# A change to a kernel

A Trainium2 kernel in raw Bass. Each change is traced through the code before it is run; then its result is given, and at the end why.

## The inputs

From the reference program:

~~~python
D_MODEL = 2048
BATCH = 1
SEQ = 256
DEPTH = 1
DEC_BATCH = 8
DEC_SEQ = 8
PAST_LEN = 256
PAGE_SIZE = 128
F32 = jnp.float32
N_META = 16
RMS_EPS = 1e-6
M_H = 4
M_DK = 128
M_DV = 256
M_CHUNK = 64
F_BIAS_INIT = 3.0
A_H = 8
A_DH = 128
IDX_H = 16
IDX_D = 64
TOPK_MAX = 256
Q_BLOCK = 128
REL_BUCKETS = 32
REL_MAX_DIST = 128
PEER_H = 8
PEER_DQ = 256
N_KEYS = 128
N_EXPERTS = N_KEYS * N_KEYS
PEER_TOPK = 16
PEER_BLOCK = 128
IN_SPLITS = (M_H * M_DK, M_H * M_DK, M_H * M_DV, M_H * M_DV, M_H, M_H,
             A_H * A_DH, A_H * A_DH, A_H * A_DH, IDX_H * IDX_D, IDX_D, IDX_H)
P_IN = sum(IN_SPLITS)
MIX = M_H * M_DV + A_H * A_DH
kernel_name = 'mlstm_dsa_peer_hybrid_step'
_drawn_inputs = setup_inputs
def setup_inputs(seed: int = 0) -> dict:
    key = jax.random.key(seed)
    ks = jax.random.split(key, 24)
    n_pages = PAST_LEN // PAGE_SIZE
    n_used = DEC_BATCH * n_pages
    n_pool = n_used + max(1, n_used // 4)
    def nrm(k, shape, s):
        return jax.random.normal(k, shape, F32) * s
    page_table = jax.random.permutation(ks[8], n_pool)[:n_used].reshape(DEC_BATCH, n_pages).astype(jnp.int32)
    return {
        'x_prompt': nrm(ks[0], (BATCH, SEQ, D_MODEL), 1.0),
        'x_sample': nrm(ks[1], (DEC_BATCH, DEC_SEQ, D_MODEL), 1.0),
        'cache_k': nrm(ks[2], (DEPTH, n_pool, PAGE_SIZE, A_H, A_DH), 1.0),
        'cache_v': nrm(ks[3], (DEPTH, n_pool, PAGE_SIZE, A_H, A_DH), 1.0),
        'cache_kidx': nrm(ks[4], (DEPTH, n_pool, PAGE_SIZE, IDX_D), 1.0),
        'state_C': nrm(ks[5], (DEPTH, DEC_BATCH, M_H, M_DK, M_DV), 0.1),
        'state_n': nrm(ks[6], (DEPTH, DEC_BATCH, M_H, M_DK), 0.1),
        'state_m': nrm(ks[7], (DEPTH, DEC_BATCH, M_H), 1.0),
        'page_table': page_table,
        'meta_tokens': nrm(ks[9], (N_META, D_MODEL), 1.0),
        'rel_bias': nrm(ks[10], (REL_BUCKETS, A_H), 0.5),
        'final_norm_g': 1.0 + nrm(ks[11], (D_MODEL,), 0.02),
        'norm1_g': 1.0 + nrm(ks[12], (DEPTH, D_MODEL), 0.02),
        'w_in': nrm(ks[13], (DEPTH, D_MODEL, P_IN), D_MODEL ** -0.5),
        'b_i': nrm(ks[14], (DEPTH, M_H), 0.1),
        'b_f': F_BIAS_INIT + nrm(ks[15], (DEPTH, M_H), 0.1),
        'mh_norm_g': 1.0 + nrm(ks[16], (DEPTH, M_H * M_DV), 0.02),
        'w_out': nrm(ks[17], (DEPTH, MIX, D_MODEL), MIX ** -0.5),
        'norm2_g': 1.0 + nrm(ks[18], (DEPTH, D_MODEL), 0.02),
        'peer_wq': nrm(ks[19], (DEPTH, D_MODEL, PEER_H * PEER_DQ), D_MODEL ** -0.5),
        'peer_k1': nrm(ks[20], (DEPTH, PEER_H, N_KEYS, PEER_DQ // 2), (PEER_DQ // 2) ** -0.5),
        'peer_k2': nrm(ks[21], (DEPTH, PEER_H, N_KEYS, PEER_DQ // 2), (PEER_DQ // 2) ** -0.5),
        'peer_u': nrm(ks[22], (DEPTH, N_EXPERTS, D_MODEL), D_MODEL ** -0.5),
        'peer_v': nrm(ks[23], (DEPTH, N_EXPERTS, D_MODEL), PEER_H ** -0.5),
    }
def setup_inputs(seed=0):
    import zlib
    import numpy as np
    out = dict(_drawn_inputs(seed))
    spreads = {}
    factors = {'final_norm_g': 8.423, 'b_f': 8.0, 'mh_norm_g': 3.107, 'norm2_g': 3.274}
    for name, (base, spread) in spreads.items():
        noise = np.random.default_rng([zlib.crc32(name.encode()), seed]).standard_normal(out[name].shape)
        drawn = base * np.exp(spread * noise) if base else spread * noise
        out[name] = __import__('jax').numpy.asarray(drawn.astype(out[name].dtype))
    for name, factor in factors.items():
        out[name] = (out[name] * factor).astype(out[name].dtype)
    return out
~~~

## The kernel

This version passes the check below. Parts that the changes do not touch are left out, as marked.

~~~python
from contextlib import ExitStack
import numpy as np
import concourse.bass as bass
from concourse import mybir
ALU = mybir.AluOpType
ACT = mybir.ActivationFunctionType
F32 = mybir.dt.float32
I32 = mybir.dt.int32
U32 = mybir.dt.uint32
FR = mybir.dt.float32r
AX_X = mybir.AxisListType.X
P = 128
D = 2048
KC = D // P
META, SEQ, SB, ST = 16, 256, 8, 8
TP = META + SEQ
TS = SB * ST
# ... lines 18 to 20 left out
AH, DH = 8, 128
# ... lines 22 to 26 left out
NK = 128
PH, PK = 8, 16
# ... lines 29 to 35 left out
J_MQ, J_MK, J_MV, J_MO, J_AQ, J_AK, J_AV, J_IQ = 0, 4, 8, 16, 24, 32, 40, 48
# ... lines 37 to 44 left out
NG, ND, NW, NF, NH = 4, 4, 6, 6, 4
# ... lines 46 to 59 left out
def constants():
# ... lines 61 to 80 left out
    out["flip"] = np.eye(P)[::-1]
    out["flip_t"] = np.kron(np.eye(AH), np.eye(ST)[::-1])
    out["bucket_hot"] = np.arange(BUCKETS)[:, None] == bucket_of(271 - np.arange(RW))[None]
    at, packed, col = {}, [], 0
    for name, a in out.items():
        at[name] = (col, a.shape)
# ... lines 87 to 89 left out
def plan_jobs():
    jobs = []
    for i in range(3):
        jobs += [("x", i, q) for q in range(KC // 4)]
    early = [(key, n % 8) for n, key in enumerate(jobs)] + [(("gcols",), 4), (("bias", 0), 5), (("bias", 1), 6)] + [(("bt", h), 4 + h % 4) for h in range(AH)]
    jobs = [("natki",)]
    jobs += [("nat", i, q) for i in range(4) for q in range(7)]
    jobs += [("cols",), ("wcol",), ("n0",), ("bs",)]
    for h in range(MH):
        jobs += [("mR", h)] + [("mS", h, j) for j in range(3)]
        jobs += [("sR", h), ("sW", h), ("sS", h)]
        jobs += [("mN", h, 0), ("mN", h, 1), ("mC", h), ("sN", h), ("mT", h, 0), ("mT", h, 1)]
        for b in range(SB):
            jobs += [("sC", h, b), ("ix", *divmod(SB * h + b, IH))]
        jobs += [("sT", h)]
    jobs += [("nout",)]
    for i in range(2):
        jobs += [("wrep",)] if i else []
        for h in range(AH + 3):
            jobs += [("aL", i, h)] if h < AH else []
            jobs += [("sI", h)] if h < SB and i else []
            jobs += [("aP", i, h - 2)] if 2 <= h < AH + 2 else []
            jobs += [("sScore",)] if h == AH and i else []
            jobs += [("aO", i, h - 3)] if h >= 3 else []
    jobs = early + [(key, n % 8) for n, key in enumerate(jobs)]
    lane = 0
    for q in range(SB + 2):
        for key, at_ in (("sL", q), ("sP", q - 1)):
            if 0 <= at_ < SB:
# ... lines 119 to 130 stand in the diff
    for n, (key, b) in enumerate(jobs):
        order[key], home[key], turn[key] = n, b, used[b]
        used[b] += 1
    return order, home, turn
def build(nc, a, o, consts, const_at):
# ... lines 136 to 138 left out
    def at(name, offset, shape, dt=F32):
        return nc.alloc_sbuf_tensor_at(name, shape, dt, offset=base + offset, align_bytes=4)
# ... lines 141 to 146 left out
    COLS = [P, P, TS]
# ... lines 148 to 152 left out
    def full_read(eng, n):
        part, k = n // KC, n % KC
        if k == KC - 1:
            take(eng, (("wo", "wq")[part], 0, 3))
        else:
            eng.wait_ge(S["wk_used"], (KC - 1) * part + k + 1)
    def tail_sync(sp, out):
        def full_rows(w, part, rows_=range(KC)):
            for k in rows_:
                n = KC * part + k
                if n >= NF:
                    full_read(sp, n - NF)
                sp.dma_start(wf[n % NF][:], w[P * k:P * k + P, :]).then_inc(wf_in[n % NF], 16)
        def weight_rows(w, part):
            for row in range(2 * KC):
                r = 2 * KC * (part - 2) + row
# ... lines 169 to 171 left out
                else:
                    last = r - NW
                    if last % KC == KC - 1:
                        take(sp, (("wo", "wq")[last // (2 * KC)], 2, 2 * (last // KC % 2) + 1))
                    else:
                        sp.wait_ge(S["wk_used"], 2 * (KC - 1) + last - last // KC + 1)
                sp.dma_start(wk[r % NW][:], w[P * k:P * k + P, HD * f:HD * f + HD]).then_inc(wk_in[r % NW], 16)
        def broadcast(dst, src, done):
            sp.dma_start(dst[:], bass.AP(tensor=src.tensor, offset=src.offset, ap=[[0, P], [1, D]])).then_inc(S[done], 16)
        sp.wait_ge(S["iqz_done"], 1)
# ... lines 182 to 189 stand in the diff
        full_rows(a["peer_wq"][0], 1, range(KC // 2))
        sp.dma_start(kT12[:], a["keys"].rearrange("d (n k) -> d n k", n=2 * PH)).then_inc(S["keys_in"], 16)
        full_rows(a["peer_wq"][0], 1, range(KC // 2, KC))
        take(sp, ("wq", 0, 3))
        sp.dma_start(h1[1][:], xp[P:2 * P]).then_inc(S["xr_in"], 16)
        for n in range(2):
            sp.dma_start(h1[2][TS * n:TS * n + TS, :], xs).then_inc(S["xr_in"], 16)
# ... lines 197 to 211 stand in the diff
                for d in range(4):
                    pe.matmul(accs[t][d][0:w, :], ident[:, 0:w], h1[t][:, 512 * d:512 * d + 512], start=True, stop=False, skip_group_check=True)
            pe.wait_ge(S["diag_done"], r + 1)
            pe.wait_ge(row_in[r % NG], 16 * (r // NG + 1))
            for d in range(4):
# ... lines 217 to 240 stand in the diff
                for k in range(KC):
                    r = 2 * KC * (part - 2) + KC * f + k
                    pe.wait_ge(wk_in[r % NW], 16 * (r // NW + 1))
                    for n in range(2):
                        for d in range(2):
                            mm = pe.matmul(outs[n][d][:], lhs[n][:, k, :], wk[r % NW][:, 512 * d:512 * d + 512], start=(k == 0), stop=(k == KC - 1))
                            if k == KC - 1:
                                close(mm)
                    if k < KC - 1:
                        mm.then_inc(S["wk_used"], 1)
                    beside()
        def project(g, beside):
            tiles = ((0,), (1, 2))[g]
            if g:
                pe.wait_ge(S["mix_dup"], 1)
            product(2 * g, (mixB, mix2), beside)
            for _ in range(3):
                beside()
            for t in tiles:
                for q in range(4):
                    b = open_bank(("xt", t, q))
                    pe.wait_ge(S["x2n_done"], 4 * t + q + 1)
                    for n in range(4):
                        mm = flip(b[:, n * P:(n + 1) * P], x2n[t][:, (4 * q + n) * P:(4 * q + n + 1) * P], P)
# ... lines 265 to 289 stand in the diff
            point[0] += 1
            while done[0] < rounds_by(point[0]) - 1:
                add_rows(done[0])
                done[0] += 1
        project(1, beside)
# ... lines 295 to 297 left out
    def weight_high(act, n):
        act.wait_ge(wf_in[n % NF], 16 * (n // NF + 1))
        if n >= NH:
            full_read(act, n - NH)
        nc.scalar.copy(wfh[n % NH][:], wf[n % NF][:]).then_inc(S["wk_hi"], 1)
    def weight_low(dve, n):
        dve.wait_ge(S["wk_hi"], n + 1)
        nc.vector.tensor_tensor(wfl[n % NF][:], wf[n % NF][:], wfh[n % NH][:].bitcast(F32), ALU.subtract).then_inc(S["wk_lo"], 1)
    def tail_scalar(act, link):
# ... lines 307 to 309 left out
        def row_squares(t):
            w = COLS[t]
            act.wait_ge(S["acc_done"], FIRST[t] + ROUNDS[t])
            for d in range(4):
                ins = nc.scalar.activation(h1[t][0:w, 512 * d:512 * d + 512], accs[t][d][0:w, :], ACT.Square, accum_out=ssq[0:w, d:d + 1])
            ins.then_inc(S["sums_sq"], 1)
        def row_root(t):
            w = COLS[t]
            act.wait_ge(S["sums_ms"], t + 1)
            nc.scalar.activation(ssq[0:w, 0:1], ssq[0:w, 0:1], ACT.Sqrt).then_inc(S["sums_rms"], 1)
# ... lines 320 to 327 left out
        def evacuate(key, dst):
            b = take(act, key)
            give(nc.scalar.copy(dst, b[:] if len(dst.shape) == 2 else b[:].rearrange("p (n w) -> p n w", n=4)), key)
        def project(g, beside):
            tiles = ((0,), (1, 2))[g]
            def squares_of(t, d):
                evacuated(act, ("wo", t, d))
# ... lines 335 to 343 stand in the diff
                for f in range(2):
                    for _ in range(KC):
                        beside()
                    for t in tiles:
                        for d in range(2):
                            ins = squares_of(t, 2 * f + d)
                ins.then_inc(S["norm_sq"], 1)
            beside()
            act.wait_ge(S["norm_ms"], g + 1)
            for t in tiles:
                ins = nc.scalar.activation(nst[t][:, 4:5], nst[t][:, 4:5], ACT.Sqrt)
            ins.then_inc(S["norm_rms"], 1)
            beside()
            beside()
            for t in tiles:
                for q in range(4):
                    if g:
                        evacuate(("xt", t, q), x2T[t][:, 4 * q:4 * q + 4, :])
                    else:
                        b = take(act, ("xt", 0, q))
                        nc.scalar.copy(lh[:, 4 * q:4 * q + 4, :], b[:].rearrange("p (n w) -> p n w", n=4)).then_inc(S["lhs_hi"], 1)
                    if q % 2:
                        beside()
# ... lines 367 to 374 stand in the diff
                        beside()
                    if f == 0:
                        act.wait_ge(S["e_done"], PH)
                    for t in tiles:
                        for d in range(2 * f, 2 * f + 2):
                            evacuate(("wq", t, d), qqn[t][:, 512 * d:512 * d + 512])
            beside()
            for t in tiles:
                for q, what in ((0, "qt"), (1, "qt"), (0, "pS"), (2, "qt"), (1, "pS"), (3, "qt"), (2, "pS"), (3, "pS")):
                    evacuate((what, t, q), (x2T if what == "qt" else sc)[t][:, 4 * q:4 * q + 4, :])
                    if what == "pS":
                        beside()
# ... lines 387 to 392 left out
        def beside():
            point[0] += 1
            while done[0] < min(rounds_by(point[0]), TOTAL):
                one_gelu(done[0])
                done[0] += 1
            if point[0] in gate_at:
                exp_gate(*gate_at[point[0]])
# ... lines 400 to 408 stand in the diff
            ids = expert2 if t == 2 else expert[t]
            for j in range(ROUNDS[t]):
                r = FIRST[t] + j
# ... lines 412 to 417 left out
    def tail_vector(dve, link):
# ... lines 419 to 427 left out
        def key_of(n):
            link(nc.vector.tensor_tensor(equal[:], rows3(placef[:, n, :]), cols3(iota[:, 0:PK]), ALU.is_equal))
            link(nc.vector.tensor_tensor(equal[:], equal[:], cols3(bestf[:, n, :]), ALU.mult))
            link(nc.vector.tensor_reduce(slot[:, n, :], equal[:], AX_X, ALU.add))
        def head_step(t, h, u):
            if u < 2:
                if h % 2 == 0 and u == 0:
                    evacuated(dve, ("pS", t, h // 2))
                top_pair(best[:, u, :], besti[:, u, :], sc[t][:, 2 * h + u, :])
                next_pair(best[:, u, :], besti[:, u, :], sc[t][:, 2 * h + u, :])
            elif u == 2:
                link(nc.vector.tensor_tensor(cand[:].rearrange("p (k j) -> p k j", k=PK), rows3(best[:, 0, :]), cols3(best[:, 1, :]), ALU.add))
                link(nc.vector.tensor_copy(bestf[:], besti[:]))
                top_pair(sums, pair, cand[:])
            elif u == 3:
# ... lines 443 to 447 left out
            elif u == 4:
                key_of(0)
            else:
                key_of(1)
                nc.vector.scalar_tensor_tensor(expert[t][:, PK * h:PK * h + PK], slot[:, 0, :], float(NK), slot[:, 1, :], ALU.mult, ALU.add).then_inc(S["e_done"], 1)
# ... lines 453 to 455 left out
        def halves():
            dve.wait_ge(S["e_done"], PH * 3)
            flat = gate[2][:].rearrange("p h k -> p (h k)")
            for n in range(2):
                half = slice(TS * n, TS * n + TS)
# ... lines 461 to 463 left out
        def diagonal(r):
            t, j = tile_of(r)
            weight = gate[t][:].rearrange("p h k -> p (h k)") if t < 2 else gate2[:]
            src = ident if t < 2 else ident2[:]
# ... lines 468 to 470 left out
            nc.vector.tensor_scalar(diag[r % ND][:, 0:COLS[t]], src, dots[t % 2][:, j:j + 1], weight[:, j:j + 1], ALU.mult, ALU.mult).then_inc(S["diag_done"], 1)
        def row_mean(t):
            w = COLS[t]
            dve.wait_ge(S["sums_sq"], t + 1)
            link(nc.vector.tensor_reduce(yst[0:w, 0:1], ssq[0:w, 0:4], AX_X, ALU.add))
            nc.vector.tensor_scalar(ssq[0:w, 0:1], yst[0:w, 0:1], 1.0 / D, EPS, ALU.mult, ALU.add).then_inc(S["sums_ms"], 1)
        def row_out(t):
            w = COLS[t]
            dve.wait_ge(S["sums_rms"], t + 1)
            link(nc.vector.reciprocal(yst[0:w, 1:2], ssq[0:w, 0:1]))
            dve.wait_ge(S["gf_in"], 16)
# ... lines 482 to 488 stand in the diff
            u = rows_in[r % NG][:, 0:D]
            nc.vector.tensor_tensor_reduce(u, u, x2n[t][:], 1.0, 0.0, ALU.mult, ALU.add, dots[t % 2][:, j:j + 1]).then_inc(S["dot_done"], 1)
        def row_work(r):
# ... lines 492 to 496 left out
        def project(g, beside):
            tiles = ((0,), (1, 2))[g]
            def add_input(t, d):
                part = slice(512 * d, 512 * d + 512)
# ... lines 501 to 511 stand in the diff
                    for _ in range(KC):
                        beside()
                    for t in tiles:
                        for d in range(2):
                            add_input(t, 2 * f + d)
            beside()
            dve.wait_ge(S["norm_sq"], g + 1)
            for t in tiles:
                link(nc.vector.tensor_reduce(nst[t][:, 5:6], nst[t][:, 0:4], AX_X, ALU.add))
                ins = nc.vector.tensor_scalar(nst[t][:, 4:5], nst[t][:, 5:6], 1.0 / D, EPS, ALU.mult, ALU.add)
            ins.then_inc(S["norm_ms"], 1)
            beside()
            dve.wait_ge(S["norm_rms"], g + 1)
            dve.wait_ge(S["g2_in"], 16)
            for t in tiles:
                link(nc.vector.reciprocal(nst[t][:, 5:6], nst[t][:, 4:5]))
                for q in range(4):
                    part = slice(512 * q, 512 * q + 512)
                    nc.vector.scalar_tensor_tensor(x2n[t][:, part], h1[t][:, part], nst[t][:, 5:6], g2[:, part], ALU.mult, ALU.mult).then_inc(S["x2n_done"], 1)
            if g == 0:
                for q in range(4):
                    b = take(dve, ("xt", 0, q))
# ... lines 534 to 549 stand in the diff
            head_step(0, 0, u)
        point, done = [0], [0]
        left = [(0, h, u) for h in range(1, PH) for u in range(HSTEPS)]
        def beside():
            point[0] += 1
            last = min(rounds_by(point[0]), TOTAL)
            step = True
            while done[0] < last or step:
                r, done[0] = done[0], min(done[0] + 1, last)
                if r < last:
                    one_dot(r)
                if done[0] == last:
                    if left:
                        head_step(*left.pop(0))
                    step = False
                if r < last:
                    diagonal(r)
                    row_work(r)
        project(1, beside)
        for t in (1, 2):
            left += [(t, h, u) for h in range(PH) for u in range(HSTEPS)]
            while left:
                beside()
            if t == 2:
                halves()
        while done[0] < TOTAL:
            beside()
        row_mean(2)
        row_out(2)
    with ctx:
        NC0 = 3 * P
        c0 = at("c0", 0, [P, NC0])
        ident, ones, iota = c0[:, 0:P], c0[:, P:2 * P], c0[:, 2 * P:3 * P]
        gcol = at("gcol", 1536, [P, 56])
        rms1 = at("rms1", 5888, [P, 6])
        small = 7232
        PR = 29696
        CH = T * 4
        projT = at("projT", PR, [P, NJ, T])
        xnat = at("xnat", PR, [P, 3, D])
        WR = PR + NJ * CH
        wring = [at(f"wring{s}", WR + s * 16384, [P, KC, LD]) for s in range(2)]
        mixA, mixB = [at(f"mix{n}", WR + 33024 + 8192 * n, [P, KC, P]) for n in range(2)]
        mixC = at("mixC", WR + 33024 + 16384, [P, KC, TS])
        mix = (mixA, mixB, mixC)
        NR = WR + 33024 + KC * CH
        mv_nat = at("mv_nat", NR, [P, 4, MH, DV + 1])
        av_nat = at("av_nat", NR + 16448, [P, 4, AH * DH])
# ... lines 598 to 676 left out
        vpage = [at(f"vpage{s}", o_, [P, 2, AH * DH]) for s, o_ in enumerate((PR, PR + 8192, SI))]
# ... lines 678 to 681 left out
        SW = PR + J_AQ * CH
        scoreS = at("scoreS", 134432, [TS, KS])
        keepS = at("keepS", TS0 + 4352, [TS, KS])
        biasS = at("biasS", 133376, [AH * ST, KS])
# ... lines 686 to 692 stand in the diff
        wk = [at(f"wk{n}", 100352 + 4096 * n, [P, HD]) for n in range(NW)]
        full_at = [100352 + 8192 * n for n in range(3)] + [62464 + 8192 * n for n in range(3)]
        wf = [at(f"wf{n}", o_, [P, D]) for n, o_ in enumerate(full_at)]
        wfl = [at(f"wfl{n}", o_, [P, D], FR) for n, o_ in enumerate(full_at)]
        wfh = [at(f"wfh{n}", o_, [P, D], FR) for n, o_ in enumerate((46080, 54272, 29696, 37888))]
        lh = at("lh", 16640, [P, KC, P], FR)
        ll = at("ll", 176384, [P, KC, P], FR)
        TK = 124928
# ... lines 701 to 713 left out
        nst = [at(f"nst{n}", TK + 3072 + 32 * n, [P, 8]) for n in range(3)]
        ident2 = at("ident2", TK + 3168, [P, TS])
        gf = at("gf", WR + 33024, [P, D])
        mix2 = at("mix2", 128512, [P, KC, P])
        x2n = [at(f"x2n{n}", 154368 + 8192 * n, [P, D]) for n in range(3)]
        x2T = [at(f"x2T{n}", o_, [P, KC, P]) for n, o_ in enumerate((178944, WR + 33024 + 8192, 128512))]
        qqn = [at(f"qqn{n}", o_, [P, D]) for n, o_ in enumerate((187136, 178944, 187136))]
        sc = [at(f"sc{n}", o_, [P, 2 * PH, NK]) for n, o_ in enumerate((187136, 178944, 187136))]
        kT12 = at("kT12", 195328, [P, 2 * PH, NK])
# ... lines 723 to 733 left out
        S = {n: sem(n) for n in (
            "const_in", "ki_sent", "v_sent", "m_sent", "nsa_done", "small_in", "x_in0", "x_in1", "x_in2", "g1_in", "mean_done", "rms_done",
# ... lines 736 to 742 left out
            "best_done", "gate_exp", "e_done", "wk_used", "wk_hi", "wk_lo", "lhs_hi", "lhs_lo", "xr_in", "g2_in", "keys_in", "norm_sq", "norm_ms", "norm_rms",
# ... lines 744 to 748 left out
        wf_in = [sem(f"wf_in{n}") for n in range(NF)]
        def take(eng, key):
            eng.wait_ge(mm_ready, JOB[key] + 1)
            return bank[HOME[key]]
        def give(ins, key):
            return ins.then_inc(bank_free[HOME[key]], 1)
        def evacuated(eng, key):
            eng.wait_ge(bank_free[HOME[key]], TURN[key] + 1)
        def banks_idle(eng, key, which=range(8)):
            for b in which:
                n = sum(1 for k in JOB if HOME[k] == b and JOB[k] <= JOB[key])
                if n > 0:
                    eng.wait_ge(bank_free[b], n)
# ... lines 762 to 773 left out
        def _(sp):
            def out(dst, src):
                outs_sent[0] += 1
                sp.dma_start(dst, src).then_inc(S["out_sent"], 16)
# ... lines 778 to 787 left out
            sp.dma_start(c0[:], consts[:, 0:NC0]).then_inc(S["const_in"], 16)
# ... lines 789 to 902 left out
        def _(pe):
            def open_bank(key):
                if TURN[key]:
                    pe.wait_ge(bank_free[HOME[key]], TURN[key])
                return bank[HOME[key]]
            def close(mm):
                mm.then_inc(mm_ready, 1)
            def flip(out_, in_, rows):
                return pe.transpose(out_, in_, ident[0:rows, 0:rows])
# ... lines 912 to 927 left out
            pe.wait_ge(S["const_in"], 16)
# ... lines 929 to 1036 left out
            for i in range(2):
# ... lines 1038 to 1040 left out
                for h in range(AH + 3):
# ... lines 1042 to 1058 left out
                    if h == AH and i:
                        b = open_bank(("sScore",))
                        pe.wait_ge(S["wz_done"], 1)
                        for q in range(SB):
                            evacuated(pe, ("sI", q))
                            mm = pe.matmul(b[0:TS, 0:KS], wz[:, q * TS:(q + 1) * TS], reluS[:, q, :], start=(q == 0), stop=(q == SB - 1))
                        close(mm)
                    if h >= 3:
                        k = i * AH + h - 3
                        b = open_bank(("aO", i, h - 3))
                        evacuated(pe, ("aP", i, h - 3))
                        for j in range(3):
                            w = NAT[j][1]
                            mm = pe.matmul(b[:, 0:P], av_nat[0:w, j, DH * (h - 3):DH * (h - 2)], probT[k % 2][0:w, j, :], start=(j == 0), stop=(j == 2))
                        close(mm)
            outs = [open_bank(("sO", n)) for n in range(2)]
            pe.wait_ge(S["qpad_done"], 1)
            for q in range(SB + 2):
# ... lines 1077 to 1086 left out
                if q >= 2:
                    n = q - 2
                    evacuated(pe, ("sP", n))
                    pe.wait_ge(S[f"v_in{n % 3}"], 32 * (n // 3 + 1))
                    for h in range(AH):
                        dst = outs[h // 4][0:TS, DH * (h % 4):DH * (h % 4) + DH]
                        for g in range(2):
                            mm = pe.matmul(dst, pz[:, g, h, TS - ST - ST * n:2 * TS - ST - ST * n], vpage[n % 3][:, g, h * DH:(h + 1) * DH],
                                           start=(n == 0 and g == 0 and h % 4 == 0), stop=False, skip_group_check=True)
                    mm.then_inc(S["sO_done"], 1)
                if 1 <= q <= SB:
                    b = open_bank(("sP", q - 1))
                    pe.wait_ge(S["probS_done"], q)
                    for j in range(2):
                        mm = flip(b[:, j * AH * ST:(j + 1) * AH * ST], logitS[(q - 1) % 2][:, P * j:P * j + P], AH * ST)
                    close(mm)
                if q == SB:
                    b = open_bank(("sQ",))
                    close(flip(b[0:TS, 0:AH * ST], newS[:], AH * ST))
            evacuated(pe, ("sQ",))
            for h in range(AH):
                mm = pe.matmul(outs[h // 4][0:TS, DH * (h % 4):DH * (h % 4) + DH], pzn[:, h, :], av_nat[0:TS, 3, h * DH:(h + 1) * DH],
# ... lines 1109 to 1120 stand in the diff
            steps = [0]
            def link(ins):
                steps[0] += 1
                ins.then_inc(S["act_step"], 1)
                act.wait_ge(S["act_step"], steps[0])
            def row_square(i):
                w = XTILES[i][1]
                act.wait_ge(S[f"x_in{i}"], (32, 16, 32)[i])
                nc.scalar.activation(squares[0:w, :], xnat[0:w, i, :], ACT.Square, accum_out=rms1[0:w, i:i + 1]).then_inc(S["square"], 1)
                act.wait_ge(S["mean_done"], i + 1)
                nc.scalar.activation(rms1[0:w, i:i + 1], rms1[0:w, i:i + 1], ACT.Sqrt).then_inc(S["rms_done"], 1)
# ... lines 1132 to 1143 left out
            def tile_out(n):
# ... lines 1145 to 1147 left out
                    ins = nc.scalar.copy(ikT[:], bank[0][:, 0:T])
                elif n == 1:
                    ins = nc.scalar.mul(iwT[:], bank[1][64:64 + IH, 0:T], scale_i)
# ... lines 1151 to 1156 stand in the diff
            row_square(2)
            token_high(1)
            token_high(2)
            for n in range(TILES + 2):
# ... lines 1161 to 1168 left out
                elif n == 9:
# ... lines 1170 to 1172 left out
                elif n == 30:
# ... lines 1174 to 1193 left out
            for h in range(MH):
                evacuated(act, ("mR", h))
                nc.scalar.activation(decay[:, 0:2, :], decay[:, 0:2, :], ACT.Exp)
                nc.scalar.activation(decay[0:META, 2, :], decay[0:META, 2, :], ACT.Exp).then_inc(S["decay_done"], 1)
                evacuated(act, ("sR", h))
                nc.scalar.activation(decayS[:], decayS[:], ACT.Exp).then_inc(S["decay_done"], 1)
                for i in range(2):
                    act.wait_ge(S["ssq"], 3 * h + i + 1)
                    nc.scalar.activation(st[:, 4 + i:5 + i], st[:, 4 + i:5 + i], ACT.Sqrt).then_inc(S["rms"], 1)
                act.wait_ge(S["ssq"], 3 * h + 3)
                nc.scalar.activation(stM[:, 2:3], stM[:, 2:3], ACT.Sqrt).then_inc(S["rms"], 1)
# ... lines 1205 to 1229 left out
            nc.scalar.copy(lh[:], mixA[:]).then_inc(S["lhs_hi"], 1)
            for q in range(SB + 1):
# ... lines 1232 to 1235 left out
                if q:
                    n = q - 1
                    b = take(act, ("sP", n))
                    if n:
                        act.wait_ge(S["sO_done"], n)
                    give(nc.scalar.copy(pz[:, 0:2, :, TS - ST:TS], b[:, 0:2 * AH * ST].rearrange("p (n h t) -> p n h t", n=2, h=AH)), ("sP", n))
            for n in range(2):
                weight_high(act, n)
# ... lines 1244 to 1249 stand in the diff
        @block.gpsimd
        def _(pool):
            evacuated(pool, ("gcols",))
            pool.wait_ge(S["proj_mm"], TILES)
            nc.gpsimd.memset(mv_nat[:, :, :, DV:DV + 1], 1.0).then_inc(S["ones_set"], 1)
            evacuated(pool, ("nat", 3, 3))
            nc.gpsimd.memset(qz[:], 0.0).then_inc(S["qz_zero"], 1)
            evacuated(pool, ("nout",))
# ... lines 1258 to 1260 left out
            for n in range(2):
                rows_ = slice(ID * n, ID * n + ID)
# ... lines 1263 to 1281 left out
        def _(dve):
            steps = [0]
            def link(ins):
                steps[0] += 1
                ins.then_inc(S["vec_step"], 1)
                dve.wait_ge(S["vec_step"], steps[0])
            def row_scale(i):
                w = XTILES[i][1]
                r, s = rms1[0:w, i:i + 1], rms1[0:w, 3 + i:4 + i]
                dve.wait_ge(S["square"], i + 1)
                nc.vector.tensor_scalar(r, r, 1.0 / D, EPS, ALU.mult, ALU.add).then_inc(S["mean_done"], 1)
# ... lines 1293 to 1303 left out
            def low(n):
                w = tile_width(n)
                dve.wait_ge(S["w_hi"], n + 1)
                part = slice(P * (n % 2), P * (n % 2) + w)
                ring = n // 2 % 2
                nc.vector.tensor_tensor(wl[ring][:, :, part], wring[ring][:, :, part], wh[n % 2][:, :, 0:w].bitcast(F32), ALU.subtract).then_inc(S["w_lo"], 1)
# ... lines 1310 to 1313 left out
            def gate_inputs():
# ... lines 1315 to 1317 left out
                nc.vector.tensor_scalar(mrow[:], b[32:32 + MH, 0:T], bf[:, 0:1], None, ALU.add).then_inc(S["gate_rows"], 1)
# ... lines 1319 to 1326 left out
            def gate_rows():
                link(nc.vector.tensor_tensor(rrow[:], bcum[:], mrow[:], ALU.subtract))
                nc.vector.tensor_tensor(crow[:], li[:], bcum[:], ALU.subtract)
                nc.vector.tensor_tensor(wrow[:, TP:T].rearrange("h (b t) -> h b t", t=ST), rrow[:, TP:T].rearrange("h (b t) -> h b t", t=ST),
                                        m0[:].rearrange("h (b a) -> h b a", a=1).to_broadcast([MH, SB, ST]), ALU.add).then_inc(S["rows_done"], 1)
# ... lines 1332 to 1382 left out
            def head_output(b, rows_, cells, e, turn, key, ht, squares_):
# ... lines 1384 to 1391 left out
                nc.vector.tensor_scalar(s2, s2, 1.0 / DV, EPS, ALU.mult, ALU.add).then_inc(S["ssq"], 1)
# ... lines 1393 to 1524 left out
            nc.vector.tensor_tensor(keepS[:], keepS[:], const("causal_s"), ALU.add).then_inc(S["keepS_done"], 1)
            dve.wait_ge(S["qpad_done"], 1)
            link(nc.vector.tensor_reduce(same8[:], ident[0:TS, 0:TS].rearrange("p (b t) -> p b t", t=ST), AX_X, ALU.add))
            for q in range(SB + 1):
                if q == 2:
                    dve.wait_ge(S["lhs_hi"], 1)
                    nc.vector.tensor_tensor(ll[:], mixA[:], lh[:].bitcast(F32), ALU.subtract).then_inc(S["lhs_lo"], 1)
# ... lines 1532 to 1598 left out
~~~

## The check

Each version is built for the chip and then run in the instruction-level simulator with its race detector on. The run must end, and the outputs must be finite and agree with the reference within bounds. A version can fail by a data race, a semaphore race, a deadlock, NaN or inf, wrong values, a read of memory that it has not written, or a refusal by the build. The simulator fills memory that was never written with NaN and refuses most reads of bytes that still belong to an earlier tile.

## Change 1, to the kernel above

~~~diff
--- before.py
+++ after.py
@@ -119,12 +119,13 @@
                 jobs.append(((key, at_), lane % 6))
                 lane += 1
     jobs.append((("sQ",), lane % 6))
-    jobs += [(("sO", 0), 6), (("sO", 1), 7), (("sT2",), 0)]
+    jobs += [(("sO", 0), 6), (("sO", 1), 7), (("sT2",), 5)]
     query_jobs = lambda t: [(("qt", t, 0), 0), (("qt", t, 1), 1), (("pS", t, 0), 2), (("qt", t, 2), 3), (("pS", t, 1), 0),
                             (("qt", t, 3), 1), (("pS", t, 2), 2), (("pS", t, 3), 3)]
     pair_jobs = lambda key: [((key, t, 2 * f + d), 2 * (t - 1) + d) for f in range(2) for t in (1, 2) for d in range(2)]
-    jobs += [(("wo", 0, d), d) for d in range(4)] + [(("xt", 0, q), q) for q in range(4)]
-    jobs += [(("wq", 0, d), d) for d in range(4)] + query_jobs(0)
+    jobs += [(("wo", 0, d), d) for d in range(4)] + [(("xt", 0, q), 4 + q) for q in range(4)]
+    jobs += [(("wq", 0, 0), 0), (("wq", 0, 1), 1), (("qt", 0, 0), 4), (("pS", 0, 0), 6), (("qt", 0, 1), 5), (("wq", 0, 2), 2), (("wq", 0, 3), 3),
+             (("pS", 0, 1), 7), (("qt", 0, 2), 0), (("qt", 0, 3), 1), (("pS", 0, 2), 2), (("pS", 0, 3), 3)]
     jobs += pair_jobs("wo") + [(("xt", t, q), q) for t in (1, 2) for q in range(4)]
     jobs += pair_jobs("wq") + query_jobs(1) + query_jobs(2)
     order, home, turn, used = {}, {}, {}, [0] * 8
@@ -182,8 +183,9 @@
         full_rows(a["w_out"][0], 0, range(3))
         xp, xs = a["x_prompt"][0], a["x_sample"].rearrange("b t d -> (b t) d")
         yp, ys = o["y_prompt"][0], o["y_sample"].rearrange("b t d -> (b t) d")
+        take(sp, ("sP", SB - 1))
+        full_rows(a["w_out"][0], 0, range(3, KC // 2))
         evacuated(sp, ("sT2",))
-        full_rows(a["w_out"][0], 0, range(3, KC // 2))
         sp.dma_start(h1[0][:], xp[0:P]).then_inc(S["xr_in"], 16)
         full_rows(a["w_out"][0], 0, range(KC // 2, KC))
         broadcast(g2, a["norm2_g"][0], "g2_in")
@@ -197,15 +199,21 @@
         broadcast(gf, a["final_norm_g"], "gf_in")
         weight_rows(a["w_out"][0], 2)
         weight_rows(a["peer_wq"][0], 3)
-        for t in range(3):
+        for t in range(2):
             sp.wait_ge(S["y_done"], t + 1)
-            out(yp[P * t:P * t + P] if t < 2 else ys, h1[t][0:COLS[t], :])
+            out(yp[P * t:P * t + P], h1[t][:])
+        for d in range(4):
+            part = slice(512 * d, 512 * d + 512)
+            sp.wait_ge(S["y_done"], 3 + d)
+            out(ys[:, part], h1[2][0:TS, part])
     def tail_tensor(pe, open_bank, close, flip):
         def add_rows(r):
             t, j = tile_of(r)
             w = COLS[t]
             if j == 0:
-                if t == 1:
+                if t == 0:
+                    banks_idle(pe, ("pS", 0, 3), range(4, 8))
+                elif t == 1:
                     banks_idle(pe, ("pS", 2, 3), range(4))
                 elif t == 2:
                     pe.wait_ge(S["y_done"], 1)
@@ -217,24 +225,67 @@
                 mm = pe.matmul(accs[t][d][0:w, :], diag[r % ND][:, 0:w], rows_in[r % NG][:, D + 512 * d:D + 512 * d + 512],
                                start=False, stop=(j == ROUNDS[t] - 1), skip_group_check=True)
             mm.then_inc(S["acc_done"], 1)
+        def sample_turn():
+            b = open_bank(("sT2",))
+            for n in range(2):
+                evacuated(pe, ("sO", n))
+            for h in range(AH):
+                mm = flip(b[:, h * TS:(h + 1) * TS], outS[:, h * DH:(h + 1) * DH], TS)
+            close(mm)
+        def query(t, q, what):
+            b = open_bank((what, t, q))
+            evacuated(pe, (("wq" if what == "qt" else "qt"), t, q))
+            for n in range(4):
+                part = slice((4 * q + n) * P, (4 * q + n + 1) * P)
+                if what == "qt":
+                    mm = flip(b[:, n * P:(n + 1) * P], qqn[t][:, part], P)
+                else:
+                    mm = pe.matmul(b[:, n * P:(n + 1) * P], x2T[t][:, 4 * q + n, :], kT12[:, 4 * q + n, :], start=True, stop=True)
+            close(mm)
+        def first_query(k):
+            if k == KC - 4:
+                query(0, 0, "qt")
+            elif k == KC - 3:
+                pe.wait_ge(S["keys_in"], 16)
+                query(0, 0, "pS")
+            elif k == KC - 2:
+                query(0, 1, "qt")
         def product(part, lhs, beside):
             key = ("wo", "wq")[part % 2]
             if part < 2:
                 outs = [open_bank((key, 0, d)) for d in range(4)]
                 if part == 0:
                     pe.wait_ge(S["lhs_lo"], 1)
-                for k in range(KC):
+                def cell(k, d):
                     n = KC * part + k
                     pe.wait_ge(S["wk_lo"], n + 1)
+                    cols = slice(512 * d, 512 * d + 512)
+                    pe.matmul(outs[d][:], lh[:, k, :], wfh[n % NH][:, cols], start=(k == 0), stop=False)
+                    pe.matmul(outs[d][:], ll[:, k, :], wfh[n % NH][:, cols], start=False, stop=False)
+                    mm = pe.matmul(outs[d][:], lh[:, k, :], wfl[n % NF][:, cols], start=False, stop=(k == KC - 1))
+                    if k == KC - 1:
+                        close(mm)
+                    elif d == 3:
+                        mm.then_inc(S["wk_used"], 1)
+                for k in range(KC - 4):
+                    if part and k % 4 == 0:
+                        evacuated(pe, ("xt", 0, k // 4))
                     for d in range(4):
-                        cols = slice(512 * d, 512 * d + 512)
-                        pe.matmul(outs[d][:], lh[:, k, :], wfh[n % NH][:, cols], start=(k == 0), stop=False)
-                        pe.matmul(outs[d][:], ll[:, k, :], wfh[n % NH][:, cols], start=False, stop=False)
-                        mm = pe.matmul(outs[d][:], lh[:, k, :], wfl[n % NF][:, cols], start=False, stop=(k == KC - 1))
-                        if k == KC - 1:
-                            close(mm)
-                    if k < KC - 1:
-                        mm.then_inc(S["wk_used"], 1)
+                        cell(k, d)
+                    if k == 0 and part == 0:
+                        sample_turn()
+                if part:
+                    evacuated(pe, ("xt", 0, 3))
+                for d in range(2):
+                    for k in range(KC - 4, KC - 1):
+                        cell(k, d)
+                for d in range(2):
+                    cell(KC - 1, d)
+                for k in range(KC - 4, KC):
+                    for d in (2, 3):
+                        cell(k, d)
+                    if part and k < KC - 1:
+                        beside(k)
                 return
             for f in range(2):
                 outs = [[open_bank((key, t, 2 * f + d)) for d in range(2)] for t in (1, 2)]
@@ -265,25 +316,19 @@
                     close(mm)
                     if q % 2:
                         beside()
+            if g == 0:
+                product(1, (), first_query)
+                for q, what in ((1, "pS"), (2, "qt"), (3, "qt"), (2, "pS"), (3, "pS")):
+                    query(0, q, what)
+                return
             evacuated(pe, ("xt", tiles[-1], 3))
             product(2 * g + 1, [x2T[t] for t in tiles], beside)
             beside()
-            if g == 0:
-                pe.wait_ge(S["keys_in"], 16)
             for t in tiles:
                 for q, what in ((0, "qt"), (1, "qt"), (0, "pS"), (2, "qt"), (1, "pS"), (3, "qt"), (2, "pS"), (3, "pS")):
-                    b = open_bank((what, t, q))
-                    evacuated(pe, (("wq" if what == "qt" else "qt"), t, q))
-                    for n in range(4):
-                        part = slice((4 * q + n) * P, (4 * q + n + 1) * P)
-                        if what == "qt":
-                            mm = flip(b[:, n * P:(n + 1) * P], qqn[t][:, part], P)
-                        else:
-                            mm = pe.matmul(b[:, n * P:(n + 1) * P], x2T[t][:, 4 * q + n, :], kT12[:, 4 * q + n, :], start=True, stop=True)
-                    close(mm)
+                    query(t, q, what)
                     if what == "pS":
                         beside()
-        banks_idle(pe, ("sT2",))
         project(0, lambda: None)
         point, done = [0], [0]
         def beside():
@@ -335,9 +380,14 @@
                 part = slice(512 * d, 512 * d + 512)
                 return nc.scalar.activation(x2n[t][:, part], h1[t][:, part], ACT.Square, accum_out=nst[t][:, d:d + 1])
             if g == 0:
-                for n in range(2, KC + 2):
+                for n in range(3, KC):
                     weight_high(act, n)
-                for d in range(4):
+                nc.scalar.activation(nst[0][:, 6:7], ident[:, 0:1], ACT.Sqrt)
+                for d in range(2):
+                    squares_of(0, d)
+                for n in range(KC, KC + 2):
+                    weight_high(act, n)
+                for d in range(2, 4):
                     ins = squares_of(0, d)
                 ins.then_inc(S["norm_sq"], 1)
             else:
@@ -367,8 +417,13 @@
             if g == 0:
                 for n in range(KC + 2, 2 * KC):
                     weight_high(act, n)
-                for d in range(4):
-                    evacuate(("wq", 0, d), qqn[0][:, 512 * d:512 * d + 512])
+                for q, what in ((0, "wq"), (1, "wq"), (0, "qt"), (0, "pS"), (1, "qt"), (2, "wq"), (3, "wq"),
+                                (1, "pS"), (2, "qt"), (3, "qt"), (2, "pS"), (3, "pS")):
+                    if what == "wq":
+                        evacuate((what, 0, q), qqn[0][:, 512 * q:512 * q + 512])
+                    else:
+                        evacuate((what, 0, q), (x2T if what == "qt" else sc)[0][:, 4 * q:4 * q + 4, :])
+                return
             else:
                 for f in range(2):
                     for _ in range(KC):
@@ -400,9 +455,11 @@
         project(1, beside)
         while done[0] < TOTAL:
             beside()
+        nc.scalar.activation(nst[0][:, 6:7], ident[:, 0:1], ACT.Sqrt)
         row_squares(2)
         row_root(2)
     def tail_pool(pool):
+        take(pool, ("wq", 0, 3))
         for t in range(3):
             if t == 2:
                 pool.wait_ge(S["c_rows"], 1)
@@ -482,7 +539,8 @@
             for d in range(4):
                 part = slice(512 * d, 512 * d + 512)
                 ins = nc.vector.scalar_tensor_tensor(h1[t][0:w, part], accs[t][d][0:w, :], yst[0:w, 1:2], gf[0:w, part], ALU.mult, ALU.mult)
-            ins.then_inc(S["y_done"], 1)
+                if t == 2 or d == 3:
+                    ins.then_inc(S["y_done"], 1)
         def one_dot(r):
             t, j = tile_of(r)
             dve.wait_ge(row_in[r % NG], 16 * (r // NG + 1))
@@ -501,11 +559,16 @@
                 b = take(dve, ("wo", t, d))
                 give(nc.vector.tensor_tensor(h1[t][:, part], h1[t][:, part], b[:], ALU.add), ("wo", t, d))
             if g == 0:
-                for n in range(2, KC + 2):
+                for n in range(2, KC):
                     weight_low(dve, n)
+                    if n == 5:
+                        samples_twice()
             dve.wait_ge(S["xr_in"], 64 if g else 16)
             if g == 0:
-                for d in range(4):
+                for d in range(2):
+                    add_input(0, d)
+                weight_low(dve, KC)
+                for d in range(2, 4):
                     add_input(0, d)
             else:
                 for f in range(2):
@@ -534,16 +597,18 @@
                     dve.wait_ge(S["lhs_hi"], q + 2)
                     give(nc.vector.tensor_tensor(ll[:, 4 * q:4 * q + 4, :], b[:].rearrange("p (n w) -> p n w", n=4),
                                                  lh[:, 4 * q:4 * q + 4, :].bitcast(F32), ALU.subtract), ("xt", 0, q))
-                for n in range(KC + 2, 2 * KC):
+                    weight_low(dve, KC + 1 + q)
+                for n in range(KC + 5, 2 * KC):
                     weight_low(dve, n)
             beside()
             for _ in range(2 * len(tiles) + 2 * KC + 1 + 4 * len(tiles)):
                 beside()
-        evacuated(dve, ("sT2",))
-        link(nc.vector.tensor_tensor(ident2[:], ident[:, 0:TS], ident[:, TS:P], ALU.add))
-        for n in range(2):
-            ins = nc.vector.tensor_copy(mix2[:, :, TS * n:TS * n + TS], mixC[:])
-        ins.then_inc(S["mix_dup"], 1)
+        def samples_twice():
+            evacuated(dve, ("sT2",))
+            link(nc.vector.tensor_tensor(ident2[:], ident[:, 0:TS], ident[:, TS:P], ALU.add))
+            for n in range(2):
+                ins = nc.vector.tensor_copy(mix2[:, :, TS * n:TS * n + TS], mixC[:])
+            ins.then_inc(S["mix_dup"], 1)
         project(0, lambda: None)
         dve.wait_ge(S["x2n_done"], 4)
         for u in range(HSTEPS):
@@ -686,7 +751,7 @@
         top8S = at("top8S", TS0 + 5408, [TS, 8])
         logitS = [at(f"logitS{s}", SW + 3200 + s * 1056, [AH * ST, KS]) for s in range(2)]
         stS = at("stS", SW + 5312, [AH * ST, 4])
-        outS = at("outS", SW + 5344, [TS, AH * DH])
+        outS = at("outS", 8192, [TS, AH * DH])
         h1 = [at(f"h1_{n}", 8192 + 8192 * n, [P, D]) for n in range(3)]
         rows_in = [at(f"rows_in{n}", 32768 + 16384 * n, [P, 2 * D]) for n in range(NG)]
         diag = [at(f"diag{n}", 98304 + 512 * n, [P, P]) for n in range(ND)]
@@ -1109,12 +1174,6 @@
                                start=False, stop=True, skip_group_check=True)
                 if h % 4 == 3:
                     close(mm)
-            b = open_bank(("sT2",))
-            for n in range(2):
-                evacuated(pe, ("sO", n))
-            for h in range(AH):
-                mm = flip(b[:, h * TS:(h + 1) * TS], outS[:, h * DH:(h + 1) * DH], TS)
-            close(mm)
             tail_tensor(pe, open_bank, close, flip)
         @block.scalar
         def _(act):
@@ -1151,6 +1210,8 @@
                 else:
                     ins = nc.scalar.copy(projT[:, n - 2, t0:T], bank[n % 4][:, t0:T])
                 ins.then_inc(S["proj_lo"], 1)
+            act.wait_ge(S["const_in"], 16)
+            nc.scalar.activation(rms1[:, 5:6], ident[:, 0:1], ACT.Sqrt)
             row_square(0)
             row_square(1)
             token_high(0)
@@ -1244,6 +1305,7 @@
             for n in range(2):
                 b = take(act, ("sO", n))
                 give(nc.scalar.copy(outS[:, 512 * n:512 * n + 512], b[0:TS, :]), ("sO", n))
+            weight_high(act, 2)
             b = take(act, ("sT2",))
             give(nc.scalar.copy(mixC[:, AH:2 * AH, :], b[:].rearrange("p (h t) -> p h t", h=AH)), ("sT2",))
             tail_scalar(act, link)
~~~

### Trace

1. Hunks in order.
 - Jobs: `sT2` to bank 5, `xt 0` to banks 4..7, first `wq`/`qt`/`pS` jobs reordered and rehomed.
 - SP: rows 3..7 of `w_out` gated by `take(sp, ("sP", SB - 1))`; `ys` sent in four parts on `y_done`.
 - PE: `banks_idle` for tile 0, `sample_turn`, `query`, `first_query`, split last four k steps, blanket `banks_idle(pe, ("sT2",))` removed.
 - ACT: `weight_high` and squares interleaved, dummy Sqrts into `nst[0][:, 6:7]` and `rms1[:, 5:6]`, `weight_high(2)` earlier, new evacuation order.
 - Pool: `take(pool, ("wq", 0, 3))`.
 - DVE: four `y_done` increments for t=2, `samples_twice` after n=5, `weight_low` interleaved.
 - `outS` moves to byte 8192.

2. `take` waits on `mm_ready >= JOB+1`, so PE closes must follow the job list. List: sO0, sO1, sT2, wo0..3, xt0..3, wq0, wq1, qt0, pS0, qt1, wq2, wq3, pS1, qt2, qt3, pS2, pS3. PE: `sample_turn` after k=0; `cell(15,0)`, `cell(15,1)`, later `cell(15,2)`, `cell(15,3)`; flips xt0..3. In part 1, wq0 and wq1 close, then k=12 calls qt0, k=13 pS0, k=14 qt1, k=15 closes wq2 and wq3, then the five listed queries. The two orders are identical.

3. Bank turns. The sL/sP lanes number 16, so sP7 has lane 15 (bank 3) and sQ bank 4. Banks 5, 6, 7 then hold sT2, sO0, sO1, all given by ACT before xt1..3 open. qt0 follows xt0 on bank 4, qt1 xt1 on 5, pS0 xt2 on 6, pS1 xt3 on 7; DVE gives every xt. qt2, qt3, pS2, pS3 follow wq0..3, which ACT gives. Removing the blanket wait leaves `open_bank` per bank, and PE writes nothing outside PSUM.

4. Does splitting k=12..15 starve the four-slot `wfh`? `cell(15, 0)` needs `wk_lo` 16. `weight_high(15)` does `full_read(11)`, needing `wk_used >= 12`, reached at k=11. Slots 0..3 then hold k=12..15 exactly. `wf` slot for n=15 needs `full_read(sp, 9)`. `wk_used` comes only at d==3, after both earlier columns of that k, and MATMULs complete in program order, so the count still means all reads of that k. Part 1: `weight_high(31)` needs 15+12=27, reached at k=11.

5. Start deadlock? PE k=0 needs `wk_lo` 1; ACT runs `weight_high(0)`, `(1)` before taking sO. Then ACT copies sO, does `weight_high(2)` (no `full_read`, row 2 loaded before the SP gate), and takes sT2, which PE closes after k=0. DVE n=5 needs `weight_high(5)`, hence `wk_used` 2, from k=1; then `samples_twice` finds sT2 given. No cycle.

6. Middle interleave. DVE after `weight_low(15)` adds inputs 0, 1; ACT squares them, then `weight_high(16)` needs `wk_used` 13, which PE reaches with no further weight. DVE `weight_low(16)`, adds 2, 3; ACT does 17, then squares 2, 3. In the q loop, q=0 uses `weight_low(17)`; q=1..3 use 18..20, whose `weight_high` follows ACT's four `lh` copies. `weight_high(20)` needs `full_read(16)`, `wk_used` 16: PE k=0 of part 1 needs only xt0 given and `wk_lo` 17, both already available. Later k use `evacuated(pe, ("xt", 0, k // 4))`, and xt3 before k=12. That is sufficient for `lh` and `ll`.

7. Does `x2T[0]` overwrite live `ll`? `ll` is 176384..184576 and `x2T[0]` starts at 178944. qt0 writes 178944..180992, `ll` k=5..8, finished. qt1 writes 180992..183040, which includes `ll` k=12 (182528..183040). Its last reads, `cell(12, 2)` and `cell(12, 3)`, precede qt1 on PE, and ACT takes qt1 first. qt2 follows wq3. `sc[0]` part q overlays `qqn[0]` part q only after flip q; parts 2 and 3 are untouched by pS0.

8. Early experts. DVE may finish head 0 while PE still reads weights, and gathers write `rows_in` 32768..98304, over `wfh` and `wf`. Closed by Pool's `take` of wq3, after the last cell. SP holds `h1[1]`, over `lh`, on the same take. `keys_in` is waited at k=13; SP issues `kT12` after n=23, which needs only `full_read(17)`.

9. Are SP's rows 3..5 loaded over live data? They fill 62464..87040. `logitS` is 65152..67264 and its last reader is the sP7 flip, which the take covers. `outS` formerly reached 71392 there and has left. `newS` and `pzn` are read after sP7, and their addresses are left out; nothing printed places them there. `outS` now fills 8192..12288; `h1[0]` is loaded over it only after `evacuated(sp, ("sT2",))`. The earlier tenants of 8192 are left out.

10. `wfh[2]` is 29696..37888, the `vpage[0]` bytes. ACT has taken sO1, so PE's last `vpage[0]` read (n=6) is complete. `mixC` (154368..158464) lies under `x2n[0]`; DVE copies it to `mix2` at n=5, before its gives of wo0 that release ACT's squares.

11. Dummy Sqrts: `rms1[:, 5:6]` is `s` for tile 2, but DVE's `row_scale(2)` waits `square` 3, raised by later ACT instructions on a strict FIFO queue. `ident` is waited by `const_in`. `nst[0]` column 6 has no printed reader; the reduce takes 0:4. Square root of 0 and 1 is finite.

12. `y_done`: t=0 gives 1, t=1 gives 2, t=2 gives 3..6; SP waits 1, 2, then `3 + d`. PE's wait for 1 keeps its meaning. `banks_idle(pe, ("pS", 0, 3), range(4, 8))` drains qt0, qt1, pS0, pS1 before tile 0 accumulates; pair jobs stay on 0..3.

13. No printed line gives a cycle, an unordered overlap or a changed result. The riskiest access is the qt1 evacuation over `ll` k=12, closed by ACT's take of qt1 after `cell(12, 3)`. The residual risk is in unseen addresses, chiefly `outS` at 8192 and row 3 over 62464. Forecast: it should pass.

Verdict before the run: it passes the check (chance of passing: 80 in 100).

### Result

The version passed the check. It also gave the right result on a Trainium2 chip.

## Why change 1 passed

A near version failed with a data race:

~~~text
RaceCondition: Single-core race (core 0)
WRITE(rows_in0_158) without proper synchronization with prior op READ(wfh2_186) which is PE instruction #3916, but this WRITE is only synchronized with PE instructions through #3914. The current op is SDMA packets on SWDGE queue 0 (qPoolDynamic) engines 0,1,2,3,4,5,6,7,8,9,10,11,12,13,14,15 (#0 on engine 0).
Prior Instruction I-5574 :  PE Matmult out=[dt.float32@bank2_set:[[512, 128], [1, 512]]] in=[dt.float32r@wfh2_186_set+1024:[[2048, 128], [1, 512]], dt.float32r@ll_189_set+1792:[[2048, 128], [1, 128]]] start_tensor_calc=False stop_tensor_calc=False tile_size=(128, 128) tile_position=(0, 0) 
[cut]
~~~

From that version to this one:

~~~diff
--- before.py
+++ after.py
@@ -460,4 +460,5 @@
         row_root(2)
     def tail_pool(pool):
+        take(pool, ("wq", 0, 3))
         for t in range(3):
             if t == 2:
~~~

The break point is how early the first experts are known. `product(1, (), first_query)` now places `query(0, 0, "pS")` inside the last weight steps, after k=13. At that point `cell(14, 2)`, `cell(14, 3)`, `cell(15, 2)` and `cell(15, 3)` are still to issue. ACT evacuates `pS` 0, and DVE can finish head 0 and raise `e_done`. The Pool gathers then write `rows_in0`, bytes 32768 to 49152, which overlap `wfh[2]` at 29696 to 37888.

`take(pool, ("wq", 0, 3))` keeps this right. It waits for the close of `cell(15, 3)`, the last reader of `wfh`, and the Trainium skill's TensorE page says MATMULs complete in program order.

The near version lacks only that line, and its message names the pair: the SWDGE write of `rows_in0` against a PE read of `wfh2`. Offsets 1024 and 1792 (14 × 128) make it the `ll` matmul of `cell(14, 2)`. Instruction #3916 stands two places after #3914, which is likely the closing matmul of `pS` 0. The deciding rule comes from code and message: ordering after an early query covers no later reader.

In the earlier kernel every `pS` job of tile 0 followed all of that tile's `wq` products, so the `e_done` chain alone covered these reads. The gather's own waits are left out.

The trace in hindsight. The forecast was right. Step 8 decided it: it asked whether gathers could land while PE still reads weights and closed that with the Pool `take` of `wq` 3. The near run shows exactly that hazard. Step 9 rested on left-out lines for `newS`, `pzn` and the earlier tenants of byte 8192; step 10's `mixC` address needs the unprinted `NJ` and `T`, though 56 and 336 give 154368. The simulator's pass settles those doubts for its checks, and the chip run gave the right result. Step 13 named the `qt` 1 copy over `ll` k=12 as riskiest; it does close as stated, since `qt` 1 follows `cell(14, 3)` on PE.

To carry over. When a change moves a consumer's first result ahead of the end of a long matmul stream, check every later DMA whose destination shares bytes with that stream's operands. It needs ordering after the last reader of those bytes, such as a wait on the stream's last reader, because the chain through the early result no longer covers it.
